# A change to a kernel

A Trainium2 kernel in raw Bass. Each change is traced through the code before it is run; then its result is given, and at the end why.

## The inputs

From the reference program:

~~~python
D_MODEL = 1024
BATCH = 1
SEQ = 1024
DEPTH = 1
PLE_DIM = 256
MIX_WIDTH = D_MODEL
POOL_WIDTH = MIX_WIDTH // 2
POOL_WINDOWS = (2, 4, 8, 16)
N_POOL_GROUPS = len(POOL_WINDOWS)
POOL_GROUP = POOL_WIDTH // N_POOL_GROUPS
HEAD_DIM = 64
ATTN_WIDTH = MIX_WIDTH - POOL_WIDTH
N_Q_HEADS = ATTN_WIDTH // HEAD_DIM
N_KV_HEADS = 2
GQA_GROUP = N_Q_HEADS // N_KV_HEADS
KV_WIDTH = N_KV_HEADS * HEAD_DIM
IN_WIDTH = POOL_WIDTH + ATTN_WIDTH + 2 * KV_WIDTH
WINDOW = 128
BLOCK = 128
D_FF = 4 * D_MODEL
LN_EPS = 1e-5
DEEPNORM_ALPHA = (2 * DEPTH) ** 0.25
DEEPNORM_BETA = (8 * DEPTH) ** -0.25
NEG_INF = -1e30
CHUNK = 64
N_PREV_CHUNKS = 8
BAND = (N_PREV_CHUNKS + 1) * CHUNK
H_A = 8
H_B = 8
W_A = H_A * HEAD_DIM
W_B = H_B * HEAD_DIM
W_MIX = W_A + W_B
W_IN = 3 * W_MIX
REL_CLIP = 128
SB_BLOCK = 128
D_FF_2 = 2816
CONV_WIDTH = 3
N_MOD = 6
EPS = 1e-6
_drawn_inputs = setup_inputs
def setup_inputs(seed=0):
    out = dict(first_inputs(seed))
    for name, value in second_inputs(seed + 1).items():
        if name != "x":
            out[name + "_2"] = value
    return out
def setup_inputs(seed=0):
    import zlib
    import numpy as np
    out = dict(_drawn_inputs(seed))
    spreads = {}
    factors = {'attn_sinks': 8.0, 'ln1_b': 2.676, 'b_ple_gate': 8.0, 'conv_b_2': 5.569}
    for name, (base, spread) in spreads.items():
        noise = np.random.default_rng([zlib.crc32(name.encode()), seed]).standard_normal(out[name].shape)
        drawn = base * np.exp(spread * noise) if base else spread * noise
        out[name] = __import__('jax').numpy.asarray(drawn.astype(out[name].dtype))
    for name, factor in factors.items():
        out[name] = (out[name] * factor).astype(out[name].dtype)
    return out
~~~

## The kernel

This version passes the check below. Parts that the changes do not touch are left out, as marked.

~~~python
import concourse.bass as bass
from concourse import mybir
from contextlib import ExitStack
F32 = mybir.dt.float32
F32R = mybir.dt.float32r
I32 = mybir.dt.int32
ALU = mybir.AluOpType
ACT = mybir.ActivationFunctionType
ds = bass.ds
P = 128
D = 1024
S = 1024
KT = D // P
RT = S // P
HB = 512
# ... lines 16 to 41 left out
        rows, at = [], list(loads)
# ... lines 43 to 48 left out
        per = [at[0] - loads[0], at[1] - loads[1]]
# ... lines 50 to 56 left out
SEG = stream_table()
# ... lines 58 to 62 left out
        self.at, self.per, self.n = i, per, 0
# ... lines 64 to 66 left out
    def link(self, ins):
        ins.then_inc(self.sem, 1)
        self.n += 1
        if self.at is None:
            self.eng.wait_ge(self.sem, self.base + self.n)
        else:
            self.eng.wait_ge(self.sem, self.at * self.per + (self.base + self.n))
def build(nc, x, p, w_in, w_pool, pool_scale, attn_sinks, w_out, ln1_g, ln1_b, w_ff1, w_ff2,
# ... lines 75 to 81 left out
    with ctx:
        ctx.enter_context(nc.allow_non_contiguous_dma("per-feature vectors go to partitions"))
        def sem(name):
            return ctx.enter_context(nc.semaphore(name))
# ... lines 86 to 90 left out
        def place(name, shape, dt, at):
            return nc.alloc_sbuf_tensor_at(name, shape, dt, offset=at)
        KB = 1024
        R_T = region(64 * KB)
        R_A = region(32 * KB)
        R_H = region(32 * KB)
        R_M = region(32 * KB)
        R_S = region(20 * KB)
        R_W = region(10 * KB)
        R_B = region(26 * KB)
        def small(name, shape, dt=F32):
            n = 4
            for s_ in shape[1:]:
                n *= s_
            return place(name, shape, dt, region((n + 31) // 32 * 32))
        actT_hi = place("actT_hi", [P, KT, S], F32R, R_T)
        actT_lo = place("actT_lo", [P, KT, S], F32R, R_T + 32 * KB)
        acc = place("acc", [P, RT, D], F32, R_A)
        ypool = place("ypool", [P, 4, S], F32, R_A)
        o1 = place("o1", [P, RT, HB], F32, R_A + 16 * KB)
# ... lines 111 to 116 stand in the diff
        def qkv_set(name, q_at, kv_at):
            return dict(
                q=(place(f"q_hi{name}", [P, S], F32R, q_at), place(f"q_lo{name}", [P, S], F32R, q_at + 4 * KB)),
# ... lines 120 to 133 left out
        evac = place("evac", [P, 2, S], F32, R_B)
        row_a = place("row_a", [P, D], F32, R_B + 8 * KB)
        row_b = place("row_b", [P, D], F32, R_B + 12 * KB)
# ... lines 137 to 141 left out
        gated2 = place("gated2", [P, D], F32, R_B + 8 * KB)
# ... lines 143 to 152 left out
        NA = WA * P
# ... lines 154 to 168 left out
        ident = small("ident", [P, P])
        flip = small("flip", [P, P])
        tri = small("tri", [P, 2, P], F32R)
# ... lines 172 to 178 stand in the diff
        c_act = small("c_act", [P, 8])
        pscale = small("pscale", [P, 4])
        b_gate = small("b_gate", [P, 8])
        gab = small("gab", [P, 8])
# ... lines 183 to 191 left out
        ssq = small("ssq", [P, 16])
        rms = small("rms", [P, 16])
        rinv = small("rinv", [P, 16])
# ... lines 195 to 198 left out
        eps = small("eps", [P, 2])
# ... lines 200 to 203 left out
        pd = ctx.enter_context(nc.psum_tensor("pd", [P, 2, 2 * HB], F32))
        pt = ctx.enter_context(nc.psum_tensor("pt", [P, 4, HB], F32))
        x_mid = nc.dram_tensor("x_mid", [S, D], F32).ap()
        ptT = pt[:, 2:4, :].rearrange("p a b -> p (a b)")
# ... lines 208 to 211 left out
        tile_done = sem("tile_done")
        m_rows = sem("m_rows")
        t_free = sem("t_free")
        x_used = sem("x_used")
        m_free = sem("m_free")
        tp_done = sem("tp_done")
        tp_hi = sem("tp_hi")
        tp_lo = sem("tp_lo")
# ... lines 220 to 239 left out
        nm_ready = sem("nm_ready")
        p_ready = sem("p_ready")
        pt_done = sem("pt_done")
        pt_hi_s = sem("pt_hi_s")
        pt_lo_s = sem("pt_lo_s")
# ... lines 245 to 248 left out
        row_rd = sem("row_rd")
        bias_cp = sem("bias_cp")
        gb_rows = sem("gb_rows")
        cv_done = sem("cv_done")
        silu_done = sem("silu_done")
        g_in = sem("g_in")
        act_one = sem("act_one")
        o_done = sem("o_done")
        row_done = sem("row_done")
# ... lines 258 to 271 left out
        ss_done = sem("ss_done")
        sq_done = sem("sq_done")
        diag_rdy = sem("diag_rdy")
        bc_mm = sem("bc_mm")
# ... lines 276 to 291 left out
        fin_rdy = sem("fin_rdy")
        stored = [sem("stored0"), sem("stored1")]
        def row_base(name):
            return {"h1": 0, "h2": 8}[name]
        TILE = {n: SEG[n]["tile"] for n in SEG}
        CH = {n: SEG[n]["chunk"] for n in SEG}
        UN = {n: SEG[n]["unit"] for n in SEG}
        T_FF, T_UP = TILE["ffa"], TILE["upa"]
        NC2 = SEG["up"]["n"]
        order = [s_[0] for s_ in SEGMENTS]
        TPJ, n_ = {}, 0
# ... lines 303 to 313 left out
        def job_plan(jobs, before, steps, total):
# ... lines 315 to 317 left out
            for g, w in enumerate(rest):
                parts[g * steps // len(rest)].append(w)
            for e, (kind, half) in enumerate(jobs):
# ... lines 321 to 326 stand in the diff
        PLAN_ALONE = job_plan(JOBS2, 0, 14, 16)
        def ended(part):
            return [(e, kind, half) for e, kind, half, k in part if k == KT - 1]
        block = ctx.enter_context(nc.Block())
        @block.sync
        def _(sp):
# ... lines 333 to 349 left out
            for c, (u, slot, _, _) in enumerate(SEG["in"]["rows"]):
                room("in", None, c)
                if c < 6:
                    col = c * P if c < 4 else 1024 + (c - 4) * P
# ... lines 354 to 404 left out
            def up_units(name, i, i0):
                m, t = 0, 0 if name == "upa" else 3
                for c, (u, slot, _, _) in enumerate(SEG[name]["rows"]):
                    room(name, None if isinstance(i, int) else i, c)
                    sp.sem_inc(loads, 1)
                    if u == "S":
                        col = (i * 4 + (t // 2 + (t % 2) * (DFF2 // P) + i0 * 4)) * P
                        sp.dma_start(raw_k(slot, 0, 8), up_t[:, :, ds(col, P)]).then_inc(raw_in[slot], 16)
                        t += 1
                    else:
                        row = (i * 4 + (m + i0 * 4)) * P
                        sp.dma_start(raw[:, slot, 0:D], w_down[ds(row, P), :]).then_inc(raw_in[slot], 16)
                        m += 1
            up_units("upa", 0, 0)
# ... lines 419 to 424 stand in the diff
            def then(ins):
                g_n[0] += 1
                ins.then_inc(gsetup, 1)
            then(pool.memset(ident[:, :], 0.0))
# ... lines 429 to 462 left out
            def split(name, i, c):
# ... lines 464 to 470 left out
                if u == "M":
# ... lines 472 to 477 left out
                    if name in ("out", "out2") and m >= 4:
# ... lines 479 to 482 left out
                        hi, lo = mw_hi[:, j, :], mw_lo[:, j, :]
                    else:
                        if j == 0 and ch > 0:
                            pool.wait_ge(m_rows, val(8, 8 * ch))
                        hi, lo = mv_hi[:, j, :], mv_lo[:, j, :]
                else:
                    T = TILE[name] + t
# ... lines 490 to 494 left out
                    elif i is not None or T >= 2:
                        pool.wait_ge(tile_done, val(seg["tiles"], T - 1))
                    hi = st_hi[:, T % 2, 0:size // P, :].rearrange("p k n -> p (k n)")
                    lo = st_lo[:, T % 2, 0:size // P, :].rearrange("p k n -> p (k n)")
                src = raw[:, slot, 0:size]
                nk = size // P
                pool.tensor_tensor(hi.rearrange("p (k n) -> p k n", n=P), src.rearrange("p (k n) -> p k n", n=P),
                                   ones[:, :].unsqueeze(1).to_broadcast([P, nk, P]), ALU.mult).then_inc(split_hi, 1)
# ... lines 503 to 508 stand in the diff
                    for c in range(SEG[name]["units"]):
                        split(name, None, c)
# ... lines 511 to 515 left out
        def _(pe):
            pe.wait_ge(consts, 1)
            def passes(out_ap, a_hi, a_lo, b_hi, b_lo, start, stop, check=False):
                pe.matmul(out_ap, a_hi, b_hi, start=start, stop=False, skip_group_check=check)
                pe.matmul(out_ap, a_hi, b_lo, start=False, stop=False, skip_group_check=check)
                return pe.matmul(out_ap, a_lo, b_hi, start=False, stop=stop, skip_group_check=check)
            def transposes(name, src, kts, halves=(0, 1)):
                for half in halves:
                    for n, kt in enumerate(kts):
                        job = TPJ[name] + half * len(kts) + n
                        if job >= 4:
                            pe.wait_ge(tp_lo, job - 3)
                        for r in range(4):
# ... lines 529 to 548 stand in the diff
                    for j in range(nk):
                        last = passes(pd[:, slot, n * HB:(n + 1) * HB], hi[:, ks + j, r * P:(r + 1) * P],
                                      lo[:, ks + j, r * P:(r + 1) * P], w[0][:, j, n * HB:(n + 1) * HB],
                                      w[1][:, j, n * HB:(n + 1) * HB], j == 0, j == nk - 1)
                last.then_inc(m_rows, 1)
            def row(r, i, ch, hi, lo, ks, nk, w, tiles=None):
                if r < 2 and tiles is not None:
                    pe.wait_ge(t_free, tiles)
                if not isinstance(i, int) or 8 * (ch + i) + r >= 2:
                    pe.wait_ge(m_free, i * 8 + (8 * ch + r - 1))
# ... lines 559 to 592 left out
            def jobs2(i, q, part):
                for e, kind, half, k in part:
                    if k == 0 or kind == "T":
                        if kind != "T" and half == 0:
                            pe.wait_ge(w_ready, i * 6 + (UN["in2a"] + 3 * q + e // 2 + 1))
                        if e in (2, 3):
                            pe.wait_ge(jb_hi, i * (2 * NJ2) + (4 * NJ1 + NJ2 * q + e - 1))
                        elif e < 2:
                            pe.wait_ge(jb_lo, i * (2 * NL2) + (4 * NJ1 + NL2 * q + e - 1))
                        else:
                            pe.wait_ge(jb_lo, i * (2 * NL2) + (4 * NJ1 + NL2 * q + e - 3))
                    if kind == "T":
                        for r in range(4):
                            last = pe.transpose(pd[:, 0, half * HB + r * P:half * HB + (r + 1) * P],
                                                v_cols[:, (4 * half + r) * P:(4 * half + r + 1) * P], ident[:, :])
                    else:
                        last = product(half, (3 * q + e // 2) % 2, half, k)
                    if k == KT - 1:
                        last.then_inc(jb_done, 1)
            def soft_pair(W, prob, pT_hi, pT_lo, kv, st, i, per, pair, qk_ready, v_ready, before, beside):
                (q_hi, q_lo), (k_hi, k_lo), (v_hi, v_lo) = kv["q"], kv["k"], kv["v"]
                def scores(s):
# ... lines 615 to 637 stand in the diff
                    hh, qt = s // 8, s % 8
                    n = min(qt, W - 1) + 1
                    if s == 0:
                        v_ready()
                        if st or pair:
                            pe.wait_ge(o_done, i * 2 + pair)
                    pe.wait_ge(pt_lo_s, i * per + (st + s + 1))
# ... lines 645 to 652 left out
                for s in range(16):
                    if s + 1 < 16:
                        scores(s + 1)
                    beside(s)
                    turn(s)
# ... lines 658 to 666 stand in the diff
                    pool_mix(t - 1)
            v_rows(5)
            pe.wait_ge(t_free, 6)
            for part in PLAN1[1]:
# ... lines 671 to 676 left out
                          lambda: pe.wait_ge(x_used, 6),
                          nothing, lambda s: jobs1(j + 1, PLAN1[1][s]) if j < 3 else None)
# ... lines 679 to 688 stand in the diff
                            transposes(name, acc, range(8), (0,))
                if name:
                    pe.wait_ge(row_done, row_base(name) + 8)
                    transposes(name, acc, range(8), (1,))
# ... lines 693 to 699 stand in the diff
                tile(i, per, UN[name] + unit, n, (T_FF if name == "ff" else T_UP) + j, rows)
            def ff_chunk(i, last=False):
# ... lines 702 to 705 left out
                pe.wait_ge(x_used, i * 4 + (T_FF + 4))
                pe.wait_ge(w_ready, i * 8 + (UN["ff"] + 5))
                for r in range(RT):
                    if r < 2:
                        pe.wait_ge(t_free, i * 4 + (T_FF + 4 + (r == 1 and not last)))
                    row(r, i, CH["ff"], hid_hi, hid_lo, 0, 4, (mv_hi, mv_lo))
                    if r == 0:
                        pe.wait_ge(ada_full, i + 1)
                        for j in range(AW // P):
                            ada = pe.matmul(pt[:, 3, j:j + 1], ada_acc[:, j * P:(j + 1) * P], ones[:, 0:1],
                                            start=True, stop=True)
                        ada.then_inc(ada_mm, 1)
# ... lines 718 to 724 stand in the diff
            pe.wait_ge(row_done, 16)
            transposes("h2", acc, range(8), (1,))
            pe.wait_ge(p_in, 16)
            transposes("p", p_rows, range(2))
            pe.wait_ge(tp_lo, TPJ["p"] + 4)
            def gate_tile(i, c):
                pe.wait_ge(w_ready, i * 2 + (UN["gate"] + c + 1))
                pe.wait_ge(m_free, 80)
# ... lines 733 to 745 left out
                last.then_inc(tile_done, 1)
            def gate_back(i, c):
                pe.wait_ge(gp_ready, i * 2 + (c + 2))
                pe.wait_ge(x_used, i * 2 + (TILE["gate"] + c - 1))
# ... lines 750 to 753 left out
            with pe.Fori(0, 4) as i:
                gate_tile(i, 0)
# ... lines 756 to 764 stand in the diff
                    if hh:
                        pe.wait_ge(bias_cp, i * 4 + (2 * pp + hh))
                    for c0 in range(0, NA, HB):
                        c1 = min(c0 + HB, NA)
                        last = pe.matmul(pt[:, 2 + c0 // HB, 0:c1 - c0], flip[:, :], bias_up[:, hh, c0:c1],
# ... lines 770 to 777 stand in the diff
                for pp in range(2):
                    def before():
                        jobs2(i, pp + 1, PLAN_A[0])
# ... lines 781 to 784 left out
            def stick_pair(pair, kv):
# ... lines 786 to 811 left out
                def outputs(s):
# ... lines 813 to 818 left out
                    for j in range(n // P):
                        qt = q0 // P + j
# ... lines 821 to 825 left out
                for s in range(NB + 2):
# ... lines 827 to 836 left out
                        sums_of(s - 1, 0, b_c)
                    if 2 <= s:
# ... lines 839 to 859 stand in the diff
                pe.wait_ge(x_used, i * 8 + (T_UP + 2 * nh))
                pe.wait_ge(w_ready, i * 12 + (UN["up"] + nh + (nh > 2)))
                for r in range(RT):
# ... lines 863 to 869 stand in the diff
        @block.scalar
        def _(act):
# ... lines 872 to 915 left out
            for t in range(5):
                tile_out(0, 0, t, evac_att)
                if t:
                    act.wait_ge(pool_mm, t)
                    act.activation(ypool[:, t - 1, :], pt[:, 0:2, :].rearrange("p a b -> p (a b)"), ACT.Copy,
                                   scale=pscale[:, t - 1:t]).then_inc(pool_out, 1)
            tile_out(0, 0, 5, evac_att)
            def job_hi(i, n, kv, ends):
                for e, kind, half in ends:
                    act.wait_ge(jb_done, i * (2 * NJ2) + (n + e + 1))
                    src = pd[:, 0, half * HB:(half + 1) * HB]
# ... lines 927 to 934 left out
                    else:
                        act.activation(kv["k"][0][:, cols], src, ACT.Copy).then_inc(jb_hi, 1)
            def soft_pair(prob, pT_hi, W, st, sinks, i, per, jobs):
                def exps(s):
                    n = (min(s % 8, W - 1) + 1) * P
                    act.wait_ge(nm_ready, i * per + (st + s + 1))
                    act.activation(prob[:, s % 2, 0:n], prob[:, s % 2, 0:n], ACT.Exp, bias=nmx[:, s:s + 1],
                                   accum_out=den[:, s:s + 1]).then_inc(p_ready, 1)
                def parts(s):
                    n = (min(s % 8, W - 1) + 1) * P
# ... lines 945 to 951 stand in the diff
                        parts(s - 1)
                        jobs(s - 1)
                parts(15)
                jobs(15)
                if sinks is not None:
                    for hh in range(2):
                        h = sinks + 4 * hh
                        act.activation(sden[:, 8 * hh:8 * hh + 8], nmx[:, 8 * hh:8 * hh + 8], ACT.Exp,
                                       bias=sink[:, h:h + 1]).then_inc(sink_e, 1)
# ... lines 961 to 1007 left out
            def gate_out(i, c):
                act.wait_ge(ple_done, i * 2 + (c + 1))
                act.wait_ge(gp_ready, i * 2 + (c + 1))
                act.activation(evac[:, 0, :], pd[:, 0, :], ACT.Copy).then_inc(ple_free, 1)
                act.wait_ge(tile_done, i * 2 + (TILE["gate"] + c + 1))
                act.activation(evac[:, 1, :], pd[:, 1, :], ACT.Sigmoid,
                               bias=b_gate[:, ds(i * 2 + c, 1)]).then_inc(t_free, 1)
# ... lines 1015 to 1029 stand in the diff
            act.dma_start(ext.ap()[:, 0:511].unsqueeze(2), bass.AP(rel_rev.tensor, 0, [[257, 8], [0, 511], [1, 1]])).then_inc(ext_in, 16)
            act.wait_ge(ext_in, 32)
            act.wait_ge(mid_out, 16 * RT)
            for part in PLAN_ALONE[1]:
                job_hi(0, 4 * NJ1, att2[0], ended(part))
            with act.Fori(0, 2) as i:
                for pp in range(2):
                    def jobs(part):
                        job_hi(i, 4 * NJ1 + NJ2 * (pp + 1), att2[(pp + 1) % 2], ended(part))
                    act.wait_ge(o_done, i * 2 + (4 + pp))
# ... lines 1040 to 1075 left out
            for pair in range(4):
                act.wait_ge(o_done, 8 + pair)
                stick_pair(pair)
# ... lines 1079 to 1100 stand in the diff
                    tile_out(i, 8, T_UP + 2 * j + 1, evac)
                    act.wait_ge(cv_done, i * 4 + (j + 1))
                    act.activation(cv[:, 0, :], cv[:, 0, :], ACT.Silu).then_inc(silu_done, 1)
                    if not last or j < nh - 1:
                        tile_out(i, 8, T_UP + 2 * j + 2, evac)
            tile_out(0, 0, T_UP, evac)
            with act.Fori(0, NC2) as i:
                up_out(i, 4)
# ... lines 1109 to 1117 stand in the diff
                               accum_out=ssq[:, r:r + 1]).then_inc(sq_done, 1)
# ... lines 1119 to 1129 stand in the diff
            link = ch.link
            def split(hi, lo, src, sem_):
                link(dve.tensor_copy(hi, src))
                dve.tensor_tensor(lo, src, hi.bitcast(F32), ALU.subtract).then_inc(sem_, 1)
# ... lines 1134 to 1182 left out
            def job_lo(i, n, kv, ends):
                for e, kind, half in ends:
# ... lines 1185 to 1187 left out
                    src = pd[:, 0, half * HB:(half + 1) * HB]
                    cols = slice(half * HB, (half + 1) * HB)
                    if kind == "Q":
                        hi, lo = kv["q"]
                        dve.scalar_tensor_tensor(out=lo[:, cols], in0=src, scalar=QSCALE, in1=hi[:, cols].bitcast(F32),
                                                 op0=ALU.mult, op1=ALU.subtract).then_inc(jb_lo, 1)
                    elif kind == "K":
                        hi, lo = kv["k"]
                        dve.tensor_tensor(lo[:, cols], src, hi[:, cols].bitcast(F32), ALU.subtract).then_inc(jb_lo, 1)
                    else:
                        hi, lo = (t_[:, 4 * half:4 * half + 4, :].rearrange("p a b -> p (a b)") for t_ in kv["v"])
                        dve.tensor_tensor(lo, src, hi.bitcast(F32), ALU.subtract).then_inc(jb_lo, 1)
            def soft_pair(prob, pT_hi, pT_lo, W, bias_ap, st, sinks, o_out, i, per, jobs):
                def top(s):
                    n = (min(s % 8, W - 1) + 1) * P
                    dve.wait_ge(s_done, i * per + (st + s + 1))
# ... lines 1204 to 1210 stand in the diff
                    if sinks is None:
                        dve.tensor_scalar(nmx[:, s:s + 1], mx[:, s:s + 1], -1.0, None, ALU.mult)\
                            .then_inc(nm_ready, 1)
                    else:
                        h = sinks + 4 * (s // 8)
                        dve.tensor_scalar(nmx[:, s:s + 1], mx[:, s:s + 1], sink[:, h:h + 1], -1.0,
                                          ALU.max, ALU.mult).then_inc(nm_ready, 1)
# ... lines 1218 to 1224 stand in the diff
                    if s:
                        low(s - 1)
                        jobs(s - 1)
                low(15)
                jobs(15)
                dve.wait_ge(pv_done, i * per + (st + 16))
# ... lines 1231 to 1298 left out
            def ff_tiles(i):
                for j in range(4):
# ... lines 1301 to 1306 left out
                    for k in (2 * j, 2 * j + 1):
# ... lines 1308 to 1310 left out
                        else:
                            ins = dve.scalar_tensor_tensor(out=ada_acc[:, :], in0=ada_raw[:, k % 2, :],
# ... lines 1313 to 1341 left out
            def gate_prod(i, c):
                dve.wait_ge(t_free, i * 2 + (TILE["gate"] + c + 1))
                dve.wait_ge(ple_free, i * 2 + (c + 2))
                dve.tensor_tensor(gprod[:, c, :], evac[:, 0, :], evac[:, 1, :], ALU.mult).then_inc(gp_ready, 1)
            def gate_add(i, c):
                dve.wait_ge(gp_mm, i * 2 + (c + 1))
                col = acc[:, :, ds((i * 2 + c) * P, P)]
                dve.tensor_tensor(col, col, pt[:, 2 * c:2 * c + 2, :].rearrange("p a (b n) -> p (a b) n", n=P),
                                  ALU.add).then_inc(x_used, 1)
            with dve.Fori(0, 4) as i:
                gate_prod(i, 0)
# ... lines 1353 to 1365 stand in the diff
            for part in PLAN_ALONE[1]:
                job_lo(0, 4 * NJ1, att2[0], ended(part))
# ... lines 1368 to 1379 left out
            def stick_pair(pair):
# ... lines 1381 to 1386 left out
                for s in range(NB + 2):
                    if s >= 2:
# ... lines 1389 to 1391 left out
                        ins = dve.tensor_tensor(lg, lg, pt[:, bank, co:co + n], ALU.subtract)
                        if onto:
                            link(ins)
                            ins = dve.tensor_tensor(lg[:, 0:P], lg[:, 0:P], drop[:, :], ALU.add)
# ... lines 1396 to 1418 left out
                for hh in range(2):
                    last = dve.tensor_copy(rows_of(0, HB + (2 * pair + hh) * 64),
                                           pt[:, hh, :].rearrange("p (r c) -> p r c", c=64))
                last.then_inc(o_done, 1)
            for pair in range(4):
# ... lines 1424 to 1441 stand in the diff
                dve.wait_ge(m_free, mf)
                link(dve.tensor_tensor(gt[:, :], pdr(r), row_gate[:, :], ALU.mult))
                dve.tensor_tensor(acc[:, r, :], acc[:, r, :], gt[:, :], ALU.add).then_inc(m_free, 1)
            dve.wait_ge(gb_rows, 2)
            dve.wait_ge(mid_in, 16)
            for c in range(2):
                for r in range(RT):
                    ch_ = CH["out2"] + c
                    gated_row(r, row_a, gated1, 8 * ch_ + r, lambda: dve.wait_ge(m_rows, 8 * ch_ + r + 1))
# ... lines 1451 to 1457 stand in the diff
                    dve.wait_ge(x_used, i * 8 + (T_UP + 2 * j))
                    for v in range(2):
                        t = T_UP + 2 * j + v
# ... lines 1461 to 1467 left out
                        ins = dve.scalar_tensor_tensor(out=y[:, 2:S], in0=u[:, 0:S - 2], scalar=cw[:, 0, ds(f, 1)],
# ... lines 1469 to 1477 left out
                    dve.wait_ge(m_rows, i * 8 + 8 * CH["up"])
                    split(hid_hi[:, j, :], hid_lo[:, j, :], cv[:, 0, :], x_used)
            with dve.Fori(0, 5) as i:
                ch.enter(i, 4 * (2 + 3 + 2) + 8)
                up_tiles(i, 4)
                for r in range(RT):
# ... lines 1484 to 1501 stand in the diff
def kernel(**inputs):
    import numpy as _np
# ... lines 1504 to 1519 left out
~~~

## The check

Each version is built for the chip and then run in the instruction-level simulator with its race detector on. The run must end, and the outputs must be finite and agree with the reference within bounds. A version can fail by a data race, a semaphore race, a deadlock, NaN or inf, wrong values, a read of memory that it has not written, or a refusal by the build. The simulator fills memory that was never written with NaN and refuses most reads of bytes that still belong to an earlier tile.

## Change 1, to the kernel above

~~~diff
--- before.py
+++ after.py
@@ -111,6 +111,7 @@
         hid_hi = place("hid_hi", [P, 4, S], F32R, R_H)
         hid_lo = place("hid_lo", [P, 4, S], F32R, R_H + 16 * KB)
         rows2 = place("rows2", [P, RT, D], F32, R_H)
+        rows3 = place("rows3", [P, RT, D], F32, R_M)
         p_rows = place("p_rows", [P, RT, 256], F32, R_H + 8 * KB)
         mv_hi = place("mv_hi", [P, 4, D], F32R, R_M)
         mv_lo = place("mv_lo", [P, 4, D], F32R, R_M + 16 * KB)
@@ -172,7 +173,7 @@
         keep = small("keep", [P, P])
         drop = small("drop", [P, P])
         ones = small("ones", [P, P])
-        diag = small("diag", [P, P])
+        diag = place("diag", [P, 16, P], F32, R_T + 32 * KB)
         modT = small("modT", [P, 48])
         b_ada = small("b_ada", [P, 48])
         c_col = small("c_col", [P, 8])
@@ -321,6 +322,10 @@
                 if kind == "T":
                     parts[total - 2 + half].append((e, kind, half, KT - 1))
             return work[:before], parts
+        def s_at(W, s):
+            return (s % 2) * HB if W * P <= HB else 0
+        def ahead(W):
+            return 2 if W * P <= HB else 1
         PLAN1 = job_plan(JOBS1, 0, 14, 16)
         PLAN_A = job_plan(JOBS2, KT, 14, 16)
         PLAN_B = job_plan(JOBS2, 0, 21, NB)
@@ -419,6 +424,11 @@
             with sp.Fori(0, NC2) as i:
                 up_units("up", i, 0)
             up_units("upb", 0, NC2)
+            for r in range(RT):
+                sp.wait_ge(fin_rdy, r + 1)
+                sp.dma_start(out[r * P:(r + 1) * P, :], evac[:, r % 2, :]).then_inc(stored[r % 2], 16)
+            sp.wait_ge(stored[0], 64)
+            sp.wait_ge(stored[1], 64)
         @block.gpsimd
         def _(pool):
             g_n = [0]
@@ -503,6 +513,8 @@
                 pool.wait_ge(split_hi, val(seg["units"], g + 1))
                 pool.tensor_tensor(lo, src, hi.bitcast(F32), ALU.subtract).then_inc(w_ready, 1)
             for name in order:
+                if name == "up":
+                    pool.wait_ge(tp_done, TPJ["m2"] + 16)
                 if name == "in2a":
                     pool.wait_ge(tile_done, TILE["in2a"])
                 if SEG[name]["n"] == 1:
@@ -529,20 +541,24 @@
                             last = pe.transpose(pt[:, job % 4, r * P:(r + 1) * P],
                                                 src[:, half * 4 + r, kt * P:(kt + 1) * P], ident[:, :])
                         last.then_inc(tp_done, 1)
-            def tile_mm(slot, nk=8):
+            def tile_mm(slot, halves=None, nk=8):
                 for half in range(2):
+                    if halves:
+                        halves(half)
                     for k in range(nk):
                         last = passes(pd[:, slot, half * HB:(half + 1) * HB], st_hi[:, slot, k, :],
                                       st_lo[:, slot, k, :], actT_hi[:, k, half * HB:(half + 1) * HB],
                                       actT_lo[:, k, half * HB:(half + 1) * HB], k == 0, k == nk - 1)
                 return last
-            def tile(i, per_u, u, per_t, t, rows=None):
+            def turned(name):
+                return lambda half: pe.wait_ge(tp_lo, TPJ[name] + 8 * (half + 1))
+            def tile(i, per_u, u, per_t, t, rows=None, halves=None):
                 pe.wait_ge(w_ready, i * per_u + (u + 1))
                 if not isinstance(i, int) or t + per_t * i >= 2:
                     pe.wait_ge(t_free, i * per_t + (t - 1))
                 if rows is not None:
                     pe.wait_ge(m_free, i * 8 + rows)
-                tile_mm(t % 2).then_inc(tile_done, 1)
+                tile_mm(t % 2, halves).then_inc(tile_done, 1)
             def row_mm(r, hi, lo, ks, nk, w):
                 slot = (r + 1) % 2
                 for n in range(2):
@@ -615,23 +631,23 @@
                     hh, qt = s // 8, s % 8
                     n = min(qt, W - 1) + 1
                     k0 = (qt - n + 1) * P
-                    if s >= 1:
-                        pe.wait_ge(nm_ready, i * per + (st + s))
-                    else:
+                    if s >= ahead(W):
+                        pe.wait_ge(nm_ready, i * per + (st + s + 1 - ahead(W)))
+                    elif s == 0:
                         qk_ready()
                     b = slice(64 * hh, 64 * hh + 64)
                     for c0 in range(0, n * P, HB):
                         c1 = min(c0 + HB, n * P)
-                        last = passes(pd[:, 1, c0:c1], q_hi[b, qt * P:(qt + 1) * P],
+                        last = passes(pd[:, 1, s_at(W, s) + c0:s_at(W, s) + c1], q_hi[b, qt * P:(qt + 1) * P],
                                       q_lo[b, qt * P:(qt + 1) * P], k_hi[b, k0 + c0:k0 + c1],
                                       k_lo[b, k0 + c0:k0 + c1], True, True)
                     last.then_inc(s_done, 1)
                 def turn(s):
                     pe.wait_ge(p_ready, i * per + (st + s + 1))
-                    if s >= 1:
-                        pe.wait_ge(pt_lo_s, i * per + (st + s))
+                    if s >= ahead(W):
+                        pe.wait_ge(pt_lo_s, i * per + (st + s + 1 - ahead(W)))
                     for j in range(min(s % 8, W - 1) + 1):
-                        last = pe.transpose(ptT[:, j * P:(j + 1) * P],
+                        last = pe.transpose(ptT[:, s_at(W, s) + j * P:s_at(W, s) + (j + 1) * P],
                                             prob[:, s % 2, j * P:(j + 1) * P], ident[:, :])
                     last.then_inc(pt_done, 1)
                 def outputs(s):
@@ -658,9 +674,8 @@
                     if s:
                         outputs(s - 1)
                 outputs(15)
-            pe.wait_ge(tp_lo, TPJ["x"] + 16)
             for t in range(6):
-                tile(0, 0, t, 0, t)
+                tile(0, 0, t, 0, t, None, turned("x") if t == 0 else None)
                 if t == 5:
                     pool_mix(3)
                 elif 1 <= t <= 3:
@@ -679,10 +694,12 @@
             pe.wait_ge(o_done, 4)
             pe.sem_inc(tile_done, 4)
             transposes("o1", o1, range(4))
-            def out_chunks(ch, u, hi, lo, name, tiles):
+            def out_chunks(ch, u, hi, lo, name, tiles, second=None):
                 for c in range(2):
                     pe.wait_ge(w_ready, u + 4 * c + 4)
                     for r in range(RT):
+                        if second and (c, r) == (0, 4):
+                            second()
                         row(r, 0, ch + c, hi, lo, 4 * c, 4, (mw_hi, mw_lo) if c else (mv_hi, mv_lo), tiles)
                         if c == 1 and name and r == 6:
                             pe.wait_ge(row_done, row_base(name) + 4)
@@ -693,7 +710,6 @@
             pe.wait_ge(yp_lo, 4)
             pe.wait_ge(tp_lo, TPJ["o1"] + 8)
             out_chunks(0, UN["out"], actT_hi, actT_lo, "h1", 10)
-            pe.wait_ge(tp_lo, TPJ["h1"] + 16)
             def chunk_tile(name, i, j, n, rows=None):
                 unit = j - 3 if j < 3 else 2 if j == 3 else j + 1
                 per = SEG[name]["units"]
@@ -718,7 +734,7 @@
                     if last and r == 6:
                         pe.wait_ge(row_done, 12)
                         transposes("h2", acc, range(8), (0,))
-            tile(0, 0, UN["ffa"], 0, T_FF, 16)
+            tile(0, 0, UN["ffa"], 0, T_FF, 16, turned("h1"))
             with pe.Fori(0, 7) as i:
                 ff_chunk(i)
             ff_chunk(7, True)
@@ -756,9 +772,11 @@
                 gate_tile(i, 1)
                 gate_back(i, 0)
                 gate_back(i, 1)
-            pe.wait_ge(row_rd, 1)
-            transposes("m1", rows2, range(8))
-            pe.wait_ge(tp_lo, TPJ["m1"] + 16)
+            def norm_transposes(name, rows, src=rows2):
+                for half in range(2):
+                    pe.wait_ge(row_rd, rows + 4 * (half + 1))
+                    transposes(name, src, range(8), (half,))
+            norm_transposes("m1", 0)
             def bias_flip(i, pp):
                 pe.wait_ge(bias_in, i * 32 + (16 * pp + 16))
                 for hh in range(2):
@@ -770,8 +788,12 @@
                                          start=True, stop=True)
                     last.then_inc(bias_mm, 1)
             pe.wait_ge(t_free, TILE["in2a"])
+            pe.wait_ge(tp_lo, TPJ["m1"] + 8)
             for part in PLAN_ALONE[1]:
-                jobs2(0, 0, part)
+                for e, kind, half, k in part:
+                    if (e, k) == (1, 0):
+                        pe.wait_ge(tp_lo, TPJ["m1"] + 16)
+                    jobs2(0, 0, [(e, kind, half, k)])
             def a_ready(i, pp, n):
                 pe.wait_ge(jb_lo, i * (2 * NL2) + (4 * NJ1 + NL2 * pp + n))
             with pe.Fori(0, 2) as i:
@@ -839,21 +861,19 @@
                         outputs(s - 2)
             for pair in range(4):
                 stick_pair(pair, att2[pair % 2])
+            pe.wait_ge(o_done, 12)
+            pe.sem_inc(tile_done, 24)
+            pe.wait_ge(diag_rdy, 1)
             for n in range(16):
-                pe.wait_ge(diag_rdy, n + 1)
-                if n == 0:
-                    pe.wait_ge(o_done, 12)
-                    pe.sem_inc(tile_done, 24)
-                pe.matmul(pt[:, n // 4, (n % 4) * P:(n % 4 + 1) * P], ones[:, :], diag[:, :],
-                          start=True, stop=True).then_inc(bc_mm, 1)
-            pe.wait_ge(row_rd, 2)
+                last = pe.matmul(pt[:, n // 4, (n % 4) * P:(n % 4 + 1) * P], ones[:, :], diag[:, n, :],
+                                 start=True, stop=True)
+            last.then_inc(bc_mm, 1)
             pe.wait_ge(gb_rows, 2)
-            transposes("o2", rows2, range(8))
-            pe.wait_ge(tp_lo, TPJ["o2"] + 16)
-            out_chunks(CH["out2"], UN["out2"], actT_hi, actT_lo, None, T_UP)
-            pe.wait_ge(row_rd, 3)
-            transposes("m2", rows2, range(8))
-            pe.wait_ge(tp_lo, TPJ["m2"] + 16)
+            norm_transposes("o2", 8)
+            pe.wait_ge(tp_lo, TPJ["o2"] + 8)
+            out_chunks(CH["out2"], UN["out2"], actT_hi, actT_lo, None, TILE["upa"],
+                       lambda: pe.wait_ge(tp_lo, TPJ["o2"] + 16))
+            norm_transposes("m2", 16, rows3)
             def up_chunk(i, nh, last=False):
                 for j in range(1, 2 * nh + (not last)):
                     chunk_tile("up", i, j, 8, 8 * CH["up"] - 2 + j if j < 3 else None)
@@ -863,7 +883,7 @@
                     if r < 2:
                         pe.wait_ge(t_free, i * 8 + (T_UP + 2 * nh + (r == 1 and not last)))
                     row(r, i, CH["up"], hid_hi, hid_lo, 0, nh, (mv_hi, mv_lo))
-            tile(0, 0, UN["upa"], 0, T_UP, 8 * CH["up"])
+            tile(0, 0, UN["upa"], 0, T_UP, 8 * CH["up"], turned("m2"))
             with pe.Fori(0, NC2) as i:
                 up_chunk(i, 4)
             up_chunk(NC2, 2, True)
@@ -945,7 +965,7 @@
                     act.wait_ge(pt_done, i * per + (st + s + 1))
                     if s >= 2:
                         act.wait_ge(pv_done, i * per + (st + s - 1))
-                    act.activation(pT_hi[:, s % 2, 0:n], ptT[:, 0:n], ACT.Copy).then_inc(pt_hi_s, 1)
+                    act.activation(pT_hi[:, s % 2, 0:n], ptT[:, s_at(W, s):s_at(W, s) + n], ACT.Copy).then_inc(pt_hi_s, 1)
                 for s in range(16):
                     exps(s)
                     if s:
@@ -1015,15 +1035,21 @@
             with act.Fori(0, 4) as i:
                 gate_out(i, 0)
                 gate_out(i, 1)
-            def row_squares(n0):
+            def row_squares(n0, dst, rows=None):
+                def root(r):
+                    act.wait_ge(sq_done, n0 + r + 1)
+                    act.activation(rms[:, r:r + 1], ssq[:, r:r + 1], ACT.Sqrt, bias=eps[:, 1:2], scale=1.0 / D)\
+                        .then_inc(ss_done, 1)
                 for r in range(RT):
-                    act.activation(rows2[:, r, :], acc[:, r, :], ACT.Square,
+                    if rows is not None:
+                        act.wait_ge(row_done, rows + r + 1)
+                    act.activation(dst[:, r, :], acc[:, r, :], ACT.Square,
                                    accum_out=ssq[:, r:r + 1]).then_inc(sq_done, 1)
-                act.wait_ge(sq_done, n0 + RT)
-                act.activation(rms[:, 0:8], ssq[:, 0:8], ACT.Sqrt, bias=eps[:, 1:2], scale=1.0 / D)\
-                    .then_inc(ss_done, 1)
+                    if r:
+                        root(r - 1)
+                root(RT - 1)
             act.wait_ge(x_used, TILE["in2a"])
-            row_squares(0)
+            row_squares(0, rows2)
             tp_scaled("m1", lambda k: modT[:, 8 + k:9 + k], lambda k: modT[:, k:k + 1])
             rel_ap = rel_rev
             act.dma_start(ext.ap()[:, 511:767], rel_ap[:, 0:256]).then_inc(ext_in, 16)
@@ -1079,22 +1105,23 @@
             act.wait_ge(o_done, 12)
             act.sem_inc(t_free, 24)
             act.dma_start(acc[:, :, :], x_mid.rearrange("(r p) n -> p r n", p=P)).then_inc(mid_in, 16)
+            ptf = pt[:, :, :].rearrange("p a b -> p (a b)")
             for n in range(16):
                 r, h = n // 2, n % 2
+                if n == 4:
+                    act.wait_ge(bc_mm, 1)
+                    act.activation(row_a[:, :], ptf[:, 0:D], ACT.Copy).then_inc(gb_rows, 1)
+                    act.activation(row_b[:, :], ptf[:, D:2 * D], ACT.Copy).then_inc(gb_rows, 1)
                 if n >= 2:
                     act.wait_ge(sq_done, 8 + n - 1)
                 act.activation(evac[:, 0, 0:HB] if n % 2 else evac[:, 0, HB:D], rows2[:, r, h * HB:(h + 1) * HB],
                                ACT.Square, accum_out=ssq[:, n:n + 1]).then_inc(sq_done, 1)
-            act.wait_ge(sq_done, 24)
-            act.activation(rms[:, 0:16], ssq[:, 0:16], ACT.Sqrt, bias=eps[:, 1:2], scale=1.0 / HB)\
-                .then_inc(ss_done, 1)
-            act.wait_ge(bc_mm, 16)
-            ptf = pt[:, :, :].rearrange("p a b -> p (a b)")
-            act.activation(row_a[:, :], ptf[:, 0:D], ACT.Copy).then_inc(gb_rows, 1)
-            act.activation(row_b[:, :], ptf[:, D:2 * D], ACT.Copy).then_inc(gb_rows, 1)
+                if h:
+                    act.wait_ge(sq_done, 8 + n + 1)
+                    act.activation(rms[:, n - 1:n + 1], ssq[:, n - 1:n + 1], ACT.Sqrt, bias=eps[:, 1:2],
+                                   scale=1.0 / HB).then_inc(ss_done, 1)
             tp_scaled("o2", lambda k: gab[:, k:k + 1], None)
-            act.wait_ge(row_done, 24)
-            row_squares(24)
+            row_squares(24, rows3, 16)
             tp_scaled("m2", lambda k: modT[:, 32 + k:33 + k], lambda k: modT[:, 24 + k:25 + k])
             def up_out(i, nh, last=False):
                 for j in range(nh):
@@ -1109,9 +1136,6 @@
             up_out(NC2, 2, True)
             act.wait_ge(x_used, (T_UP + 8 * NC2) + 4)
             act.dma_start(row_g[:, :], spread(final_g_2, 0, D)).then_inc(g_in, 16)
-            def store(r):
-                act.wait_ge(fin_rdy, r + 1)
-                act.dma_start(out[r * P:(r + 1) * P, :], evac[:, r % 2, :]).then_inc(stored[r % 2], 16)
             for r in range(RT):
                 act.wait_ge(row_done, 24 + r + 1)
                 act.activation(sq_junk[:, :], acc[:, r, :], ACT.Square,
@@ -1119,11 +1143,6 @@
                 act.wait_ge(sq_done, 32 + r + 1)
                 act.activation(rms[:, r:r + 1], ssq[:, r:r + 1], ACT.Sqrt, bias=eps[:, 1:2], scale=1.0 / D)\
                     .then_inc(ss_done, 1)
-                if r:
-                    store(r - 1)
-            store(RT - 1)
-            act.wait_ge(stored[0], 64)
-            act.wait_ge(stored[1], 64)
         @block.vector
         def _(dve):
             ch = Chain(dve, vchain)
@@ -1204,7 +1223,7 @@
                     if s >= 2:
                         dve.wait_ge(pt_done, i * per + (st + s - 1))
                     dve.memset(nmx[:, s:s + 1], 0.0)
-                    link(dve.tensor_tensor_reduce(out=prob[:, s % 2, 0:n], in0=pd[:, 1, 0:n],
+                    link(dve.tensor_tensor_reduce(out=prob[:, s % 2, 0:n], in0=pd[:, 1, s_at(W, s):s_at(W, s) + n],
                                                   in1=bias_ap(s // 8)[:, W * P - n:W * P], scale=1.0,
                                                   scalar=-3e38, op0=ALU.add, op1=ALU.max,
                                                   accum_out=mx[:, s:s + 1]))
@@ -1218,7 +1237,7 @@
                 def low(s):
                     n = (min(s % 8, W - 1) + 1) * P
                     dve.wait_ge(pt_hi_s, i * per + (st + s + 1))
-                    dve.tensor_tensor(pT_lo[:, s % 2, 0:n], ptT[:, 0:n], pT_hi[:, s % 2, 0:n].bitcast(F32),
+                    dve.tensor_tensor(pT_lo[:, s % 2, 0:n], ptT[:, s_at(W, s):s_at(W, s) + n], pT_hi[:, s % 2, 0:n].bitcast(F32),
                                       ALU.subtract).then_inc(pt_lo_s, 1)
                 for s in range(16):
                     top(s)
@@ -1353,13 +1372,13 @@
                 gate_prod(i, 1)
                 gate_add(i, 0)
                 gate_add(i, 1)
-            def scaled_rows(n, rd):
-                dve.wait_ge(ss_done, n)
-                link(dve.reciprocal(rinv[:, 0:8], rms[:, 0:8]))
-                for r in range(RT):
-                    last = dve.tensor_scalar(rows2[:, r, :], acc[:, r, :], rinv[:, r:r + 1], None, ALU.mult)
-                last.then_inc(row_rd, 1)
-            scaled_rows(1, 1)
+            def scaled_row(r, n, dst):
+                dve.wait_ge(ss_done, n + r + 1)
+                link(dve.reciprocal(rinv[:, r:r + 1], rms[:, r:r + 1]))
+                dve.tensor_scalar(dst[:, r, :], acc[:, r, :], rinv[:, r:r + 1], None, ALU.mult)\
+                    .then_inc(row_rd, 1)
+            for r in range(RT):
+                scaled_row(r, 0, rows2)
             tp_lo_scaled("m1")
             def rows_of(i, col):
                 return rows2[:, :, ds(i * 256 + col, 64)]
@@ -1424,18 +1443,16 @@
                 stick_pair(pair)
             dve.sem_inc(x_used, 24)
             for n in range(16):
-                if n:
-                    dve.wait_ge(bc_mm, n)
                 col = 16 + n if n < 8 else 40 + n - 8
-                dve.tensor_scalar(diag[:, :], ident[:, :], modT[:, col:col + 1], None, ALU.mult)\
-                    .then_inc(diag_rdy, 1)
-            dve.wait_ge(ss_done, 2)
-            link(dve.reciprocal(rinv[:, :], rms[:, :]))
-            for n in range(16):
-                r, h = n // 2, n % 2
-                last = dve.tensor_scalar(rows2[:, r, h * HB:(h + 1) * HB], rows2[:, r, h * HB:(h + 1) * HB],
-                                         rinv[:, n:n + 1], None, ALU.mult)
-            last.then_inc(row_rd, 1)
+                last = dve.tensor_scalar(diag[:, n, :], ident[:, :], modT[:, col:col + 1], None, ALU.mult)
+            last.then_inc(diag_rdy, 1)
+            for r in range(RT):
+                dve.wait_ge(ss_done, 8 + r + 1)
+                link(dve.reciprocal(rinv[:, 2 * r:2 * r + 2], rms[:, 2 * r:2 * r + 2]))
+                for h in range(2):
+                    last = dve.tensor_scalar(rows2[:, r, h * HB:(h + 1) * HB], rows2[:, r, h * HB:(h + 1) * HB],
+                                             rinv[:, 2 * r + h:2 * r + h + 1], None, ALU.mult)
+                last.then_inc(row_rd, 1)
             tp_lo_scaled("o2")
             def gated_row(r, row_gate, gt, mf, sem_wait):
                 sem_wait()
@@ -1451,7 +1468,9 @@
                     if c:
                         dve.wait_ge(m_free, 8 * ch_ + r + 1)
                         dve.sem_inc(row_done, 1)
-            scaled_rows(3, 3)
+                        if r:
+                            scaled_row(r - 1, 16, rows3)
+            scaled_row(RT - 1, 16, rows3)
             tp_lo_scaled("m2")
             def up_tiles(i, nh):
                 for j in range(nh):
@@ -1484,18 +1503,22 @@
                     gated_row(r, row_b, gated2, i * 8 + (8 * CH["up"] + r), lambda: dve.wait_ge(m_rows, i * 8 + (8 * CH["up"] + r + 1)))
             ch.leave(5)
             up_tiles(NC2, 2)
-            for r in range(RT):
-                gated_row(r, row_b, gated2, 8 * CH["upb"] + r, lambda: dve.wait_ge(m_rows, 8 * CH["upb"] + r + 1))
-                dve.wait_ge(m_free, 8 * CH["upb"] + r + 1)
-                dve.sem_inc(row_done, 1)
-            dve.wait_ge(g_in, 16)
-            for r in range(RT):
-                dve.wait_ge(ss_done, 4 + r)
+            def final_row(r):
+                dve.wait_ge(ss_done, 24 + r + 1)
                 link(dve.reciprocal(rinv[:, r:r + 1], rms[:, r:r + 1]))
                 if r >= 2:
                     dve.wait_ge(stored[r % 2], 16 * (r // 2))
                 dve.scalar_tensor_tensor(out=evac[:, r % 2, :], in0=acc[:, r, :], scalar=rinv[:, r:r + 1],
                                          in1=row_g[:, :], op0=ALU.mult, op1=ALU.mult).then_inc(fin_rdy, 1)
+            for r in range(RT):
+                gated_row(r, row_b, gated2, 8 * CH["upb"] + r, lambda: dve.wait_ge(m_rows, 8 * CH["upb"] + r + 1))
+                dve.wait_ge(m_free, 8 * CH["upb"] + r + 1)
+                dve.sem_inc(row_done, 1)
+                if r == 0:
+                    dve.wait_ge(g_in, 16)
+                else:
+                    final_row(r - 1)
+            final_row(RT - 1)
 _INS = ["x", "p", "w_in", "w_pool", "pool_scale", "attn_sinks", "w_out", "ln1_g", "ln1_b", "w_ff1", "w_ff2",
         "ln2_g", "ln2_b", "w_ple", "w_ple_gate", "b_ple_gate", "c_2", "w_ada_2", "b_ada_2", "w_in_2",
         "rel_bias_2", "g_a_2", "g_b_2", "w_out_2", "w_up_2", "conv_w_2", "conv_b_2", "w_down_2", "final_g_2"]
~~~

### Trace

1. The diff, hunk by hunk.
- `rows3` [P,8,1024] F32 is laid over R_M (mv_hi/mv_lo). `diag` becomes [P,16,P] at R_T+32 KB, over actT_lo.
- `s_at`/`ahead`: for W*P <= 512, scores and transposed probabilities alternate between two banks (pd slot 1, pt 2/3), two steps ahead.
- SP takes the output stores (`fin_rdy`, `stored`).
- Pool waits `tp_done` TPJ["m2"]+16 before "up".
- `tile`/`tile_mm` get a per-half wait `turned`, on `tp_lo`.
- m1, o2, m2 norms go row by row: `sq_done`, `ss_done`, `row_rd` counts change. `bc_mm` and `diag_rdy` become single increments.
- The row_a/row_b copies move to n == 4. `final_row` interleaves with the last gated rows.

2. Space: rows3 takes 8*1024*4 = 32768 bytes, exactly R_M's 32 KB. diag takes 16*128*4 = 8192 bytes, within actT_lo's 32 KB. Both lie in existing regions, and the old small diag is gone, so SBUF does not grow.

3. Scores with W = 2 (WINDOW 128, BLOCK 128). s=0 writes pd[:,1,0:..], s=1 writes pd[:,1,512:..], s=2 returns to the first bank after `nm_ready` >= st+1. top(0) reads that bank through `link`, which waits for it, before the nm_ready increment. s=15 waits st+14, which is top(13), the same parity. Does the unwaited scores(1) of a new pair overwrite a bank top(15) still reads? PE passed turn(15), which waits `p_ready` st+16; that follows nm_ready and so top(15). For the first pair `pe.wait_ge(t_free, 6)` covers tile 5's slot 1. With W = 5, 640 > 512, so s_at is 0, ahead is 1, and the values equal the old ones: s>=1 waits st+s.

4. Transposed probabilities. ptT is 1024 wide, so offset 512 is pt bank 3. turn(2) waits pt_lo_s st+1, i.e. low(0); turn(15) waits st+14, low(13). ACT's parts(s) and DVE's low(s) read the same bank in order through `pt_hi_s`; parts(s+1) is on the other bank, so no same-bank ACT/DVE pair arises. turn(0) and turn(1) of a later pair follow outputs(15), which waited `pt_lo_s` st+16. prob[s%2] is still guarded by DVE's wait on pt_done st+s-1, and pT_hi by pv_done. Is bank 3 otherwise in use there? Pool mixes use pt[:,0:2], and the "x" jobs were waited for by tile 0's second half. The output lines and v_rows are left out; turn(1)'s p_ready follows DVE's top(1), behind DVE's earlier work. Nothing printed conflicts.

5. Half waits. `transposes` numbers jobs TPJ + half*8 + n, so tp_lo TPJ+8 means columns 0:512 of all eight kt are split. tile_mm half 0 reads exactly actT[:, k, 0:512]; half 1 waits +16. This holds for x, h1 and m2. For m1, the first wait is +8, and `(e, k) == (1, 0)` waits +16. JOBS2 is left out; jobs2's printed `half == 0` weight wait beside `e // 2` shows pairs (half 0, half 1), so e=0 reads half 0. Splitting the part into one-element lists keeps the waits and increments, since each depends on its own element. For out2, rows 0..3 read columns r*128 up to 512, and `second` waits +16 before row 4. A hidden positional call of tile_mm with nk cannot be checked.

6. Norm counts. sq_done: m1 reaches 8, o2 24, m2 32, and the final part waits 32+r+1. ss_done: m1 8, o2 one per odd n → 16, m2 24, final 24+r+1. row_rd: 8, 16, 24, with PE waits 4/8, 12/16, 20/24. All agree with the constants. In m1, root(0) runs after Square(1) with sq_done >= 1; the increments come from ACT alone, whose queue is strict FIFO per the Trainium skill's PSUM page. DVE writes dst row r only after ss_done n+r+1, hence after Square(r) wrote it.

7. diag over actT_lo. Do PE products still read it? The jobs for the last pair ended with `jb_done`, awaited in ACT's job_hi, whose `jb_hi` DVE's job_lo awaits before the last stick pair; DVE writes diag after all stick pairs. The 16 writes touch separate columns and the last raises diag_rdy; DVE is FIFO. PE reads it in 16 matmuls. tp_lo_scaled("o2") overwrites it only behind o2 transposes, which PE issues after `gb_rows` 2, itself after bc_mm. That settles it. Output: 16*128 = 2048 columns, four banks, four disjoint slices each; every matmul starts and stops, so cleared bits in a bank harm no partial sum. The old pt readers ended by o_done 12.

8. ACT at n == 4 waits bc_mm 1. Could DVE be waiting for ACT first? DVE writes diag before `ss_done, 8 + r + 1`, and PE needs only o_done 12 and diag_rdy. No cycle. row_a/row_b sit at R_B+8 KB and up, clear of evac's first 4 KB used as junk.
   The pair root at n=1 waits sq_done 10 and writes rms[0:2]; at n=15 it waits 24 and writes rms[14:16]. DVE then scales rows2[r], whose two squares have ended.

9. rows3 over mv. Square(0) of m2 waits row_done 17. That follows m_rows of out2 chunk 1 row 0, and PE completes matmuls in program order, so all chunk 0 products from mv are over; chunk 1 reads mw. `if name in ("out", "out2") and m >= 4` sends the rest to mw. Could Pool refill mv first? After out2 comes upa; chunk_tile's `unit = j - 3` places three stationary units before "up", so no M unit appears there. The M units of "up" come after `pool.wait_ge(tp_done, TPJ["m2"] + 16)`, when PE has read rows3 for all 16 jobs.
   Does that wait deadlock? m2 transposes need out2 weights, DVE and ACT only. Pool's third upa unit waits tile_done of the first upa tile, which follows the same transposes. No cycle.
   mw's placement is left out; rows3 avoids R_H, and mv is a different region in use beside mw.

10. DVE in out2 chunk 1: at r, row_done becomes 17+r, then scaled_row(r-1) waits ss_done 16+r. ACT issues Square(r) once row_done is 17+r, then root(r-1) gives 16+r. At r=1: row_done 18, Square(1), root(0), ss_done 17, scaled_row(0) waits 17. The last, scaled_row(7), waits 24, from root(7) after the loop. acc[r-1] is complete by `dve.wait_ge(m_free, ...)`. These links are outside Fori, so Chain's per-trip constant `4 * (2 + 3 + 2) + 8` is untouched.

11. Final part. r=0: row_done 25, then g_in 16; ACT issued that DMA before its row loop, after x_used of the last up tile, which DVE has passed. r=1: row_done 26, final_row(0) waits 25, given by ACT's root of row 0. evac[0] is written after DVE's conv readings ended; gated2 at R_B+8 KB does not touch evac. final_row(2) waits stored[0] 16, with that slot's one DMA in flight, then fin_rdy 3 lets SP store. SP's last waits are 4*16 = 64 each. SP has issued every load by then, and no load waits on fin_rdy. row_g and sq_junk placements are left out; their writes begin on the same conditions as before. Beside them evac and rinv are now written earlier, and old final rows already overlapped ACT's squares.

12. Weighing: every count matches and no cycle shows. The riskiest access is the write of rows3 into mv, closed by row_done 17 on one side and Pool's tp_done wait on the other. What remains open lies in unprinted placements and callers. The forecast is a pass.

Verdict before the run: it passes the check (chance of passing: 82 in 100).

### Result

The version passed the check.

## Why change 1 passed

A near version failed with a data race:

~~~text
RaceCondition: Single-core race (core 0)
WRITE(rows2_56) without proper synchronization with prior op READ(mw_hi_82) which is PE instruction #9841, but this WRITE is only synchronized with PE instructions through #9816.
Prior Instruction I-8767 :  PE Matmult wait:S[m_free]>=89 out=[dt.float32@pd_set+1024:[[2048, 128], [1, 512]]] in=[dt.float32r@mw_hi_82_set:[[4096, 128], [1, 512]], dt.float32r@actT_hi_49_set+4352:[[8192, 128], [1, 128]]] start_tensor_calc=True stop_tensor_calc=False tile_size=(128, 128) tile_position=(0, 0) 
[cut]
~~~

From that version to this one (the hunks that bear on the fault; 2 others are left out):

~~~diff
--- before.py
+++ after.py
@@ -112,4 +112,5 @@
         hid_lo = place("hid_lo", [P, 4, S], F32R, R_H + 16 * KB)
         rows2 = place("rows2", [P, RT, D], F32, R_H)
+        rows3 = place("rows3", [P, RT, D], F32, R_M)
         p_rows = place("p_rows", [P, RT, 256], F32, R_H + 8 * KB)
         mv_hi = place("mv_hi", [P, 4, D], F32R, R_M)
@@ -513,4 +514,6 @@
                 pool.tensor_tensor(lo, src, hi.bitcast(F32), ALU.subtract).then_inc(w_ready, 1)
             for name in order:
+                if name == "up":
+                    pool.wait_ge(tp_done, TPJ["m2"] + 16)
                 if name == "in2a":
                     pool.wait_ge(tile_done, TILE["in2a"])
@@ -871,5 +874,5 @@
             out_chunks(CH["out2"], UN["out2"], actT_hi, actT_lo, None, TILE["upa"],
                        lambda: pe.wait_ge(tp_lo, TPJ["o2"] + 16))
-            norm_transposes("m2", 16)
+            norm_transposes("m2", 16, rows3)
             def up_chunk(i, nh, last=False):
                 for j in range(1, 2 * nh + (not last)):
@@ -1033,5 +1036,5 @@
                 gate_out(i, 0)
                 gate_out(i, 1)
-            def row_squares(n0, rows=None):
+            def row_squares(n0, dst, rows=None):
                 def root(r):
                     act.wait_ge(sq_done, n0 + r + 1)
@@ -1041,5 +1044,5 @@
                     if rows is not None:
                         act.wait_ge(row_done, rows + r + 1)
-                    act.activation(rows2[:, r, :], acc[:, r, :], ACT.Square,
+                    act.activation(dst[:, r, :], acc[:, r, :], ACT.Square,
                                    accum_out=ssq[:, r:r + 1]).then_inc(sq_done, 1)
                     if r:
@@ -1119,5 +1122,5 @@
                                    scale=1.0 / HB).then_inc(ss_done, 1)
             tp_scaled("o2", lambda k: gab[:, k:k + 1], None)
-            row_squares(24, 16)
+            row_squares(24, rows3, 16)
             tp_scaled("m2", lambda k: modT[:, 32 + k:33 + k], lambda k: modT[:, 24 + k:25 + k])
             def up_out(i, nh, last=False):
@@ -1370,11 +1373,11 @@
                 gate_add(i, 0)
                 gate_add(i, 1)
-            def scaled_row(r, n):
+            def scaled_row(r, n, dst):
                 dve.wait_ge(ss_done, n + r + 1)
                 link(dve.reciprocal(rinv[:, r:r + 1], rms[:, r:r + 1]))
-                dve.tensor_scalar(rows2[:, r, :], acc[:, r, :], rinv[:, r:r + 1], None, ALU.mult)\
+                dve.tensor_scalar(dst[:, r, :], acc[:, r, :], rinv[:, r:r + 1], None, ALU.mult)\
                     .then_inc(row_rd, 1)
             for r in range(RT):
-                scaled_row(r, 0)
+                scaled_row(r, 0, rows2)
             tp_lo_scaled("m1")
             def rows_of(i, col):
@@ -1467,6 +1470,6 @@
                         dve.sem_inc(row_done, 1)
                         if r:
-                            scaled_row(r - 1, 16)
-            scaled_row(RT - 1, 16)
+                            scaled_row(r - 1, 16, rows3)
+            scaled_row(RT - 1, 16, rows3)
             tp_lo_scaled("m2")
             def up_tiles(i, nh):
~~~

The place most likely to break is the m2 norm, which now starts while out2's chunk 1 is still multiplying. `row_squares(24, rows3, 16)` lets ACT write after `row_done` 17, one finished row of chunk 1, while PE still has rows to do with `(mw_hi, mw_lo) if c else (mv_hi, mv_lo)`.

The near version wrote those squares to `rows2`. Its message sets a WRITE of `rows2_56` against a PE READ of `mw_hi_82`. `m_free>=89` and `actT_hi` offset 4352 = 4*1024+256 fit chunk 1, row 2. A row takes 2*4*3 = 24 matmuls, so #9816 is likely row 0's last and #9841 row 2's first; the write is then likely ACT's first Square. mw's placement is left out, but the message shows the overlap.

Here `place("rows3", [P, RT, D], F32, R_M)` covers mv, read only by chunk 0 within out2. The Trainium skill says matmuls complete in program order, so `row_done` 17 covers every mv read. On the other side `pool.wait_ge(tp_done, TPJ["m2"] + 16)` keeps Pool from refilling mv before PE has transposed `rows3`. Dropping that wait alone: not run. The deciding rule, that a reused buffer needs its readers ordered before the write, is the message's.

The trace in hindsight. Step 9 decided it: `row_done` 17 frees mv, chunk 1 reads mw, and Pool's `tp_done` wait guards the refill. Its remark that "mw's placement is left out" is answered by the message: mw overlaps `rows2`, so with squares starting at `row_done` 17 they could not stay in `rows2`. Steps 4, 5, 7 and 11 rested partly on left-out lines (the `v_rows` and output code, JOBS2, the stick-pair jobs, `row_g` and `sq_junk` placements); the pass shows no conflict there in the simulator, and nothing about the chip.

To carry over. When a norm is started row by row before the preceding product has ended, check which weight buffer the remaining rows still read, and that the scratch overlays only one whose readers the awaited count covers and whose next refill waits for the scratch's last read.
